# A change to a kernel

A Trainium2 kernel in Tile. Each change is traced through the code before it is run; then its result is given, and at the end why.

## The inputs

From the reference program:

~~~python
D_MODEL = 1024
BATCH = 1
SEQ = 512
DEPTH = 1
DEC_BATCH = 1
DEC_SEQ = 2048
PAST_LEN = 128
N_HEADS = 16
N_KV_HEADS = 4
HEAD_DIM = 64
ATTN_WIDTH = N_HEADS * HEAD_DIM
KV_WIDTH = N_KV_HEADS * HEAD_DIM
WINDOW = 128
BLOCK = 128
ROPE_THETA = 10000.0
POOL_WIDTH = D_MODEL
POOL_WINDOWS = (2, 4, 8, 16)
N_POOL_GROUPS = 4
POOL_GROUP = POOL_WIDTH // N_POOL_GROUPS
N_BRANCHES = 2
RMS_EPS = 1e-6
NEG_INF = -1e30
IN_WIDTH = 2 * POOL_WIDTH + 2 * ATTN_WIDTH + 2 * KV_WIDTH + N_BRANCHES * D_MODEL
kernel_name = "hybrid_pool_swa_gated_encoder"
_drawn_inputs = setup_inputs
def setup_inputs(seed: int = 0) -> dict:
    key = jax.random.key(seed)
    ks = jax.random.split(key, 12)
    f32 = jnp.float32
    nrm = lambda k, shape, s: jax.random.normal(k, shape, f32) * s
    return {
        "x_prompt": nrm(ks[0], (BATCH, SEQ, D_MODEL), 1.0),
        "x_sample": nrm(ks[1], (DEC_BATCH, DEC_SEQ, D_MODEL), 1.0),
        "norm_pre": 1.0 + nrm(ks[2], (DEPTH, D_MODEL), 0.05),
        "w_in": nrm(ks[3], (DEPTH, D_MODEL, IN_WIDTH), D_MODEL ** -0.5),
        "w_pool_group": nrm(ks[4], (DEPTH, N_POOL_GROUPS, POOL_GROUP, POOL_GROUP), POOL_GROUP ** -0.5),
        "pool_scale": 1.0 + nrm(ks[5], (DEPTH, POOL_WIDTH), 0.1),
        "w_pool_proj": nrm(ks[6], (DEPTH, POOL_WIDTH, D_MODEL), POOL_WIDTH ** -0.5),
        "attn_sink": nrm(ks[7], (DEPTH, N_HEADS), 1.0),
        "w_attn_proj": nrm(ks[8], (DEPTH, ATTN_WIDTH, D_MODEL), ATTN_WIDTH ** -0.5),
        "w_out": nrm(ks[9], (DEPTH, D_MODEL, D_MODEL), D_MODEL ** -0.5),
        "norm_post": 1.0 + nrm(ks[10], (DEPTH, D_MODEL), 0.05),
    }
def setup_inputs(seed=0):
    import zlib
    import numpy as np
    out = dict(_drawn_inputs(seed))
    spreads = {}
    factors = {'attn_sink': 8.0}
    for name, (base, spread) in spreads.items():
        noise = np.random.default_rng([zlib.crc32(name.encode()), seed]).standard_normal(out[name].shape)
        drawn = base * np.exp(spread * noise) if base else spread * noise
        out[name] = __import__('jax').numpy.asarray(drawn.astype(out[name].dtype))
    for name, factor in factors.items():
        out[name] = (out[name] * factor).astype(out[name].dtype)
    return out
~~~

## The kernel

This version passes the check below. Parts that the changes do not touch are left out, as marked.

~~~python
from contextlib import ExitStack
import numpy as np
import concourse.bass as bass
import concourse.tile as tile
from concourse import mybir
from concourse._compat import with_exitstack
F32 = mybir.dt.float32
F32R = mybir.dt.float32r
BF16 = mybir.dt.bfloat16
AF = mybir.ActivationFunctionType
ALU = mybir.AluOpType
PSUM = bass.MemoryType.PSUM
DRAM = bass.MemoryType.DRAM
D = 1024
SP, SS = 512, 2048
TOK = SP + SS
NKT = 8
TB = 512
HD = 64
NKV = 4
WIN = 128
NEG = -1e30
EPS = 1e-6
POOLW = (2, 4, 8, 16)
NPAIR = 26
BLOCKS = ((0, 768), (768, 1664), (1664, 2560))
HALF = 448
ORDER = ("M1", "M6", "M2", "M5", "M7", "M3", "M4")
WOP = {"M1": "A11", "M2": "A12", "M3": "S4", "M4": "A22", "M5": "S1", "M6": "S2", "M7": "S3"}
XOP = {"M1": "B11", "M2": "B21", "M3": "B22", "M4": "T4", "M5": "T1", "M6": "T2", "M7": "T3"}
SOPS = ("S2", "S1", "S3", "S4")
XS = ("B11", "T2", "B21", "T1", "T3", "B22", "T4")
NX = 7 * 2 * 4 * HALF
TILES = 7
S_AT, T_AT, V_AT, PERIOD = (0, 1, 3, 5), (3, 5, 8), (9, 11, 13), 12
CUTS = (28, 46, 64)
PUTS0, PUTS = (8, 14, 20, 26, 40, 44, 60, 62), (2, 5, 8, 11, 16, 20, 44, 48)
TASKS = ((62, 166), (36, 164), (36, 176))
NLATE, LATE1 = 5, 4
NW, NZ, NH, NR = 7, 6, 4, 3
@with_exitstack
def encoder(ctx, tc, a, out):
    nc = tc.nc
    V, A, G, T = nc.vector, nc.scalar, nc.gpsimd, nc.tensor
    const = ctx.enter_context(tc.tile_pool(name="const", bufs=1))
    sb = ctx.enter_context(tc.tile_pool(name="sb", bufs=1))
    ps = ctx.enter_context(tc.tile_pool(name="ps", bufs=1, space=PSUM))
    dr = ctx.enter_context(tc.tile_pool(name="dr", bufs=1, space=DRAM))
    PS = {"g": 2, "s": 3, "t": 2, "o": 1}
    def psum(tag):
        return ps.tile([128, 512], F32, tag=tag, bufs=PS[tag], name="ps_" + tag)
    def ztile(dt=F32):
        return sb.tile([128, 1024], dt, tag="z", bufs=NZ, name="z")
    def htile():
        return sb.tile([128, 512], F32, tag="h", bufs=NH, name="h")
    def utile():
        return sb.tile([128, 512], F32, tag="u", bufs=4, name="u")
    def stile():
        return sb.tile([128, 512], F32, tag="s", bufs=2, name="s")
    def rtile():
        return sb.tile([128, 1536], F32, tag="R", bufs=NR, name="R")
    def qtile(dt=F32):
        return sb.tile([128, 2048], dt, tag="Q", bufs=2, name="Q")
    def half_tile():
        return sb.tile([128, 512], F32, tag="A21", bufs=2, name="A21")
    def rope_tile():
        return sb.tile([128, 2, 896], F32, tag="rope", bufs=1, name="rope")
    def row_tile():
        return sb.tile([128, 896], F32, tag="rbc", bufs=1, name="rbc")
    def wtile():
        return sb.tile([128, 2, 512], F32R, tag="w", bufs=NW, name="w")
    def load(shape, src, tag):
        t = const.tile(shape, F32, tag=tag, name=tag)
        nc.sync.dma_start(t, src)
        return t
    def move(dst, src):
        nc.sync.dma_start(dst.bitcast(F32), src.bitcast(F32))
    def store(dst, src):
        G.dma_start(dst.bitcast(F32), src.bitcast(F32))
    def scratch(name, shape, dt=F32):
        return dr.tile(shape, dt, tag=name, bufs=1, name=name)
    def hi_lo(hi, lo, src):
        A.copy(hi, src)
        V.tensor_sub(lo, src, hi.bitcast(F32))
    arena = const.tile([128, NX], F32R, tag="arena", name="arena")
    def region(off, *shape):
        n = int(np.prod(shape))
        x = arena[:, off:off + n]
        if len(shape) == 2:
            x = x.rearrange("p (a b) -> p a b", a=shape[0])
        return x
    mhalf = const.tile([128, 8], F32, tag="mhalf", name="mhalf")
    V.memset(mhalf, -0.5)
    ones = const.tile([128, 1], F32, tag="ones", name="ones")
    V.memset(ones, 1.0)
    rcol = const.tile([128, TOK // 128], F32, tag="rcol", name="rcol")
    xrow = [scratch(f"t{s}_{k}", [128, 4 * (b - a_)]) if s else None for s, (a_, b) in enumerate(BLOCKS) for k in range(4)]
    n0 = BLOCKS[0][1]
    rawu = [scratch(f"rawu{f}", [128, n0 + 24]) for f in range(8)]
    rawg = [scratch(f"rawg{f}", [128, n0]) for f in range(8)]
    ucarry = const.tile([128, 8, 16], F32, tag="ucarry", name="ucarry")
    gcarry = const.tile([128, 8, 8], F32, tag="gcarry", name="gcarry")
    cst = {"mask": const.tile([128, 384], F32, tag="mask", name="mask")}
    wp = [scratch(f"wpool{f}", [128, 1024]) for f in range(8)]
    swd = [scratch(f"sw{p}", [128, 2048]) for p in range(NPAIR)]
    qd = [scratch(f"q{kv}", [128, 4, TOK]) for kv in range(NKV)]
    kd = scratch("k", [128, NKV, TOK])
# ... lines 108 to 114 left out
    def mm3(o, xs, ys, start, stop, more=False):
        T.matmul(o, lhsT=xs[0], rhs=ys[0], start=start, stop=False, skip_group_check=more)
        T.matmul(o, lhsT=xs[0], rhs=ys[1], start=False, stop=False, skip_group_check=more)
        T.matmul(o, lhsT=xs[1], rhs=ys[0], start=False, stop=stop, skip_group_check=more)
    class Item:
        def __init__(self, make, tiles=1):
            self.make, self.tiles, self.w = make, tiles, None
        def load(self):
            if self.w is None:
                self.w = self.make()
    def run(prog, tiles):
        order = []
        for it, f in prog:
            if it is not None and it not in order[-40:]:
                order.append(it)
        pos = {id(it): i for i, it in enumerate(order)}
        for it, f in prog:
            if it is not None:
                left = tiles
                for x in order[pos[id(it)]:]:
# ... lines 135 to 139 left out
    def fold():
        steps, fetches = [], []
        def raw_load(src, n):
            raw = (htile, utile)[n % 2 if n < 4 else 0]()
            nc.sync.dma_start(raw, src)
            return raw
        def split(raw):
            w = wtile()
            hi_lo(w[:, 0, :], w[:, 1, :], raw)
            return w
        for g in range(4):
            for half in range(2):
                hs = slice(half * 512, (half + 1) * 512)
                n, raws = 2 * g + half, []
                def fetch(g=g, hs=hs, n=n, raws=raws):
                    raws += [raw_load(x, n) for x in (a["w_pool_group"][g], a["wu_t"][2 * g, :, hs], a["wu_t"][2 * g + 1, :, hs])]
                def make(n=n, raws=raws, fetch=fetch):
                    if n < 4:
                        fetch()
                    return [split(x) for x in raws]
                fetches.append(fetch)
                it = Item(make, 3)
                st = {}
                for i in range(4):
                    def f(it=it, st=st, i=i, g=g, half=half):
# ... lines 165 to 170 left out
                        if i % 2 == 1:
# ... lines 172 to 175 left out
                            for c in range(2):
                                dst = wp[2 * g + c][:, k0 * 128:(k0 + 2) * 128].rearrange("p (r c) -> p r c", r=2)
                                store(dst, tv[:, :, c * 128:(c + 1) * 128])
                    steps.append((it, f))
        return steps, fetches
    ssqs = {}
    def first_stats(k, x):
        t0, t1 = BLOCKS[0][0] // 128, BLOCKS[0][1] // 128
        n = t1 - t0
        if k == 0:
            ssqs["a"] = row_tile()[:, 0:128 * n]
# ... lines 187 to 192 left out
        if k == 7:
# ... lines 194 to 196 left out
            ssqs[0] = sb.tile([128, 16], F32, tag="ssq", bufs=2, name="ssq")
            V.tensor_copy(ssqs[0][:, 0:n], p[:, 0:n])
    def stats_load(s, ts):
        if s not in ssqs:
            ssqs[s] = sb.tile([128, 16], F32, tag="ssq", bufs=2, name="ssq")
        res = []
        for t in ts:
            for j in range(2):
                res.append((t, j, htile()))
                nc.sync.dma_start(res[-1][2], a["x"][t * 128:(t + 1) * 128, j * 512:(j + 1) * 512])
        return res
    def stats_sum(s, xs):
        t0 = BLOCKS[s][0] // 128
        for t, j, x in xs:
            i = 8 * j + t - t0
            A.activation(x, x, AF.Square, accum_out=ssqs[s][:, i:i + 1])
    rbc = {}
    def rstd(s):
        t0, t1 = BLOCKS[s][0] // 128, BLOCKS[s][1] // 128
        n, ssq = t1 - t0, ssqs[s]
        if s > 0:
            G.tensor_add(ssq[:, 0:n], ssq[:, 0:n], ssq[:, 8:8 + n])
        G.tensor_scalar(ssq[:, 0:n], ssq[:, 0:n], 1.0 / D, EPS, op0=ALU.mult, op1=ALU.add)
        G.tensor_tensor(rcol[:, t0:t1], ssq[:, 0:n], mhalf[:, 0:n], ALU.pow)
    def prep_r(s):
        t0, t1 = BLOCKS[s][0] // 128, BLOCKS[s][1] // 128
        rbc[s] = row_tile()
        for c in range(t0, t1, 4):
            n = min(4, t1 - c)
            p = psum("t")
            for i in range(n):
                T.transpose(p[:, i * 128:(i + 1) * 128], rcol[:, c + i:c + i + 1].to_broadcast([128, 128]), cst["ident"])
            A.copy(rbc[s][:, (c - t0) * 128:(c - t0 + n) * 128], p[:, 0:n * 128])
    def normed(s, k, t):
        W = BLOCKS[s][1] - BLOCKS[s][0]
        V.scalar_tensor_tensor(t[:, 0:W], t[:, 0:W], cst["gpre"][:, k:k + 1], rbc[s][:, 0:W], ALU.mult, ALU.mult)
    def load_xt(s, k, t):
        a_, b = BLOCKS[s]
        nc.sync.dma_start(t[:, 0:b - a_], a["xt"][k, :, a_:b])
        return t
    def xop(r):
        off = XS.index(r) * 8 * HALF
        return [region(off + e * 4 * HALF, 4, HALF) for e in range(2)]
    X = {r: xop(r) for r in XS}
    def put(r, k, src):
        w = src.shape[-1]
        hi_lo(X[r][0][:, k, 0:w], X[r][1][:, k, 0:w], src)
    def first_operands():
        s = 0
        W = BLOCKS[s][1] - BLOCKS[s][0]
# ... lines 247 to 259 left out
        yield
        t1, t2 = [], []
        for k in range(4):
            normed(s, k + 4, h[k + 4])
            t1.append(utile()[:, 0:w])
            t2.append(htile()[:, 0:w])
            V.tensor_sub(t1[k], h[k][:, r], h[k][:, l])
            V.tensor_sub(t2[k], h[k + 4][:, r], t1[k])
            put("T2", k, t2[k])
        yield
# ... lines 270 to 273 left out
        for k in range(4):
            put("T1", k, t1[k])
            V.tensor_sub(h[k][:, r], h[k][:, r], h[k + 4][:, r])
        yield
# ... lines 278 to 286 left out
    PIECE = {"B11": 0, "B21": 2, "B22": 3, "T1": 4, "T2": 5, "T3": 6, "T4": 7}
    def later_load(s, k, c):
        a_, b = BLOCKS[s]
        w = (b - a_) // 2
        res = []
        for j in range(2):
            t = htile()[:, 0:w].rearrange("p (i t) -> p i t", i=2)
            nc.sync.dma_start(t, a["xt"][k + 4 * j, :, a_:b].rearrange("p (i t) -> p i t", i=2)[:, :, c * w // 2:(c + 1) * w // 2])
            res.append(t)
        return res
    def later_form(s, k, c, xs):
        x1, x2 = xs
        W = BLOCKS[s][1] - BLOCKS[s][0]
        w = W // 2
        cs = slice(c * w // 2, (c + 1) * w // 2)
        ta, tb = (htile()[:, 0:w].rearrange("p (i t) -> p i t", i=2) for _ in range(2))
        for x, i in ((x1, k), (x2, k + 4)):
            V.scalar_tensor_tensor(x, x, cst["gpre"][:, i:i + 1], rbc[s][:, 0:W].rearrange("p (i t) -> p i t", i=2)[:, :, cs], ALU.mult, ALU.mult)
        V.tensor_sub(ta[:, 0, :], x1[:, 1, :], x1[:, 0, :])
        V.tensor_sub(ta[:, 1, :], x2[:, 1, :], ta[:, 0, :])
        V.tensor_sub(tb[:, 0, :], x1[:, 1, :], x2[:, 1, :])
        V.tensor_sub(tb[:, 1, :], x2[:, 0, :], ta[:, 1, :])
        row = xrow[4 * s + k].rearrange("p (j t) -> p j t", j=8)
        store(row[:, 0, cs], x1[:, 0, :])
        for i, t in enumerate((x2, ta, tb)):
            store(row[:, 2 * i + 2:2 * i + 4, cs], t)
    pieces = {}
    def fetch_operand(s, r):
        w = (BLOCKS[s][1] - BLOCKS[s][0]) // 2
        pieces[r] = []
        for k in range(4):
            t = htile()[:, 0:w]
            nc.sync.dma_start(t, xrow[4 * s + k][:, PIECE[r] * w:(PIECE[r] + 1) * w])
            pieces[r].append(t)
    def put_operand(r):
        for k, t in enumerate(pieces.pop(r)):
            put(r, k, t)
    class Pair:
        def __init__(self, s, n, srcs):
            self.s, self.n, self.srcs = s, n, srcs
            self.R, self.S = None, {}
            self.items = {r: Item(lambda r=r: self.op(WOP[r])) for r in ORDER}
        def raw(self):
            if self.R is not None:
                return
            self.R = rtile()
            for c0, c1, src in self.srcs:
                nc.sync.dma_start(self.R[:, c0:min(c1, 1536)], src[:, 0:min(c1, 1536) - c0])
            if self.s == 0:
                self.A21 = half_tile()
                src = self.srcs[-1][2]
                nc.sync.dma_start(self.A21, src[:, src.shape[-1] - 512:])
        def sums(self):
# ... lines 340 to 342 left out
            S = self.S = {n: q[:, i * 512:(i + 1) * 512] for i, n in enumerate(SOPS)}
# ... lines 344 to 352 left out
        def op(self, n):
            self.raw()
            if n[0] == "S":
                self.sums()
            src = self.S[n] if n[0] == "S" else self.R[:, ("A11", "A12", "A22").index(n) * 512:][:, 0:512]
            w = wtile()
            hi_lo(w[:, 0, :], w[:, 1, :], src)
            return w
    def pair_steps(pair, post, slot):
        s = pair.s
        w = (BLOCKS[s][1] - BLOCKS[s][0]) // 2
        st, steps = {}, []
        tags = {"A": "g", "B": "s", "C": "o" if slot else "s"}
        def add(u, half, acc, t):
            with tc.high_priority():
                for dst, c in post.dst(u, half):
                    V.tensor_add(dst, acc[:, c], t[:, c])
            post.done(u, half)
        for r in ORDER:
            def f(r=r):
                bank = {"M1": "A", "M2": "A", "M6": "B", "M5": "B", "M3": "B", "M7": "C", "M4": "C"}[r]
                first = r in ("M1", "M6", "M7")
                if first:
                    st[bank] = psum(tags[bank])[:, 0:w]
                acc = st[bank]
                wt = pair.items[r].w
                xh, xl = X[XOP[r]]
                for k in range(4):
                    c = slice(k * 128, (k + 1) * 128)
                    mm3(acc, (wt[:, 0, c], wt[:, 1, c]), (xh[:, k, 0:w], xl[:, k, 0:w]), first and k == 0, k == 3, not first)
                if r == "M1":
                    st["s"] = stile()[:, 0:w]
                    with tc.high_priority():
                        A.copy(st["s"], acc)
                elif r == "M6":
                    st["U2"] = utile()[:, 0:w]
                    with tc.high_priority():
                        V.tensor_add(st["U2"], acc, st["s"])
                elif r == "M2":
                    post.start()
                    with tc.high_priority():
                        for dst, c in post.dst(0, 0):
                            post.first(dst, acc[:, c])
                    post.done(0, 0)
                elif r == "M5":
                    st["U4"] = utile()[:, 0:w]
                    with tc.high_priority():
                        V.tensor_add(st["U4"], acc, st["s"])
                elif r == "M7":
                    add(1, 1, acc, st["U4"])
                elif r == "M3":
                    add(0, 1, acc, st["s"])
                else:
                    add(1, 0, acc, st["U2"])
                    post.finish()
            steps.append((pair.items[r], f))
        return steps
    class Post:
        def __init__(self, s):
            self.s = s
            self.a, self.b = BLOCKS[s]
            self.W = self.b - self.a
            self.w = self.W // 2
        def start(self):
            self.z = [ztile(), ztile()]
        def dst(self, u, half):
            return [(self.z[u][:, half * self.w:(half + 1) * self.w], slice(0, self.w))]
        def first(self, dst, src):
            A.copy(dst, src)
        def done(self, u, half):
            pass
        def finish(self):
            pass
    class Gate(Post):
        def __init__(self, s, to, fs):
            super().__init__(s)
            self.to, self.fs = to, fs
        def first(self, dst, src):
            A.activation(dst, src, AF.Sigmoid)
        def done(self, u, half):
            if (u, half) != (0, 0):
                d = self.dst(u, half)[0][0]
                A.activation(d, d, AF.Sigmoid)
        def finish(self):
            for z, f in zip(self.z, self.fs):
                store(self.to[f][:, self.a:self.b], z[:, 0:self.W])
    class Silu(Post):
        def __init__(self, s, fs):
            super().__init__(s)
            self.fs = fs
        def finish(self):
            g = ztile()[:, 0:self.W]
            for z, f in zip(self.z, self.fs):
                z = z[:, 0:self.W]
                A.activation(g, z, AF.Sigmoid)
                V.tensor_mul(z, z, g)
                store(sld[f][:, self.a:self.b], z)
    rope = {}
    def load_rope(s, n):
        a_, b = BLOCKS[s]
        t = rope_tile()
        nc.sync.dma_start(t[:, :, 0:b - a_], a[n][:, :, a_:b])
        rope[0] = t
    class Rope(Post):
        def __init__(self, s, to):
            super().__init__(s)
            self.to = to
        def finish(self):
            W = self.W
            x1, x2 = (z[:, 0:W] for z in self.z)
            cs, sn = rope[0][:, 0, 0:W], rope[0][:, 1, 0:W]
            t1, t2 = ztile()[:, 0:W], ztile()[:, 0:W]
            V.tensor_mul(t1, x1, cs)
            V.tensor_mul(t2, x2, sn)
            V.tensor_sub(t1, t1, t2)
            V.tensor_mul(x2, x2, cs)
            V.tensor_mul(x1, x1, sn)
            V.tensor_add(x2, x2, x1)
            for c, (y, spare) in enumerate(((t1, t2), (x2, x1))):
                hi, lo = spare.bitcast(F32R), y.bitcast(F32R)
                hi_lo(hi, lo, y)
                for e, z in enumerate((hi, lo)):
                    rows = slice((2 * e + c) * 32, (2 * e + c + 1) * 32)
                    for h in range(4):
                        store(self.to[rows, h, self.a:self.b], z[32 * h:32 * h + 32, :])
    class Values(Post):
        def tr_steps(self):
            steps = []
            n = self.W // 128
            for c in range(0, n, 2):
                def f(c=c):
                    m = min(2, n - c)
                    p = psum("t")
                    for i in range(m):
                        for u in range(2):
                            T.transpose(p[:, i * 256 + u * 128:i * 256 + (u + 1) * 128], self.z[u][:, (c + i) * 128:(c + i + 1) * 128], cst["ident"])
                    src = p.rearrange("p (i h d) -> p i h d", i=2, h=4)
                    for i in range(m):
                        vt = htile().bitcast(F32R).rearrange("p (h d) -> p h d", h=4)
                        hi_lo(vt[:, :, 0:64], vt[:, :, 64:128], src[:, i, :, :])
                        store(vd[:, :, self.a // 128 + c + i, :], vt)
                steps.append(f)
            return steps
    class Pool(Post):
        def __init__(self, s, f):
            super().__init__(s)
            self.f = f
            self.last = self.b == TOK
        def start(self):
            super().start()
            u = self.z[0]
            if self.s == 0:
                V.memset(u[:, 0:16], 0.0)
                V.memset(u[:, 16 + SP:24 + SP], 0.0)
            else:
                V.tensor_copy(u[:, 0:16], ucarry[:, self.f, :])
                V.tensor_copy(self.z[1][:, 0:8], gcarry[:, self.f, :])
            self.n = 16 + self.W + (8 if self.s == 0 or self.last else 0)
            if self.last:
                V.memset(u[:, 16 + self.W:24 + self.W], 0.0)
        def dst(self, u, half):
            t0 = half * self.w
            if u == 1:
                return [(self.z[1][:, 8 + t0:8 + t0 + self.w], slice(0, self.w))]
            cuts = [t0, t0 + self.w]
            if self.s == 0 and t0 < SP < t0 + self.w:
                cuts.insert(1, SP)
            return [(self.z[0][:, c + 16 + (8 if self.s == 0 and c >= SP else 0):][:, 0:d - c], slice(c - t0, d - t0)) for c, d in zip(cuts, cuts[1:])]
        def finish(self):
            f, s, W, n = self.f, self.s, self.W, self.n
            u, g = self.z
            V.tensor_copy(ucarry[:, f, :], u[:, 16 + W + (8 if s == 0 else 0) - 16:16 + W + (8 if s == 0 else 0)])
            if s > 0 or f >= NLATE:
                self.silu()
                V.tensor_copy(gcarry[:, f, :], g[:, W:W + 8])
                self.pool()
                return
            sg = sb.tile([128, 8], F32, tag="sg", bufs=2, name="sg")
# ... lines 531 to 534 left out
        def silu(self):
            f, W, g = self.f, self.W, self.z[1]
            self.t = [ztile()]
            sg = self.t[0][:, 0:W]
            z = g[:, 8:8 + W]
            A.activation(sg, z, AF.Sigmoid)
            V.scalar_tensor_tensor(z, z, cst["pscale"][:, f:f + 1], sg, ALU.mult, ALU.mult)
        def pool(self):
            f, s, W, n = self.f, self.s, self.W, self.n
            u, g = self.z
            m = n - 16
            edges = [(8, 0), (SP, 1), (SP + 16, 0)] if s == 0 else [(m - 8, 1)] if self.last else []
            x = pool_mean(f // 2, u, m, self.t, ztile, edges)
            for xo, go, c, t in [(8, 8, SP, 0), (SP + 16, SP + 8, W - SP - 8, SP)] if s == 0 else [(0, 0, m, self.a - 8)]:
                V.tensor_mul(x[:, xo:xo + c], x[:, xo:xo + c], g[:, go:go + c])
                store(pbd[f][:, t:t + c], x[:, xo:xo + c])
    def pool_mean(k, u, m, tmp, more, edges):
        w = POOLW[k]
        x, c0, st = u, 8 - w // 2, 1
        while st < w:
            c = m + w - 2 * st
            if len(tmp) < 2 and st > 1:
                tmp.append(more())
            d = tmp[0] if x is not tmp[0] else tmp[1]
            V.tensor_add(d[:, 0:c], x[:, c0:c0 + c], x[:, c0 + st:c0 + st + c])
            x, c0, st = d, 0, 2 * st
        for o, e in edges:
            G.tensor_mul(x[:, o:o + 8], x[:, o:o + 8], cst["edge"][:, k, e, :])
            G.tensor_scalar(x[:, o:o + 8], x[:, o:o + 8], float(w), None, op0=ALU.mult)
        V.scalar_tensor_tensor(x[:, 0:m], x[:, 0:m], 1.0 / w, u[:, 8:8 + m], ALU.mult, ALU.subtract)
        return x
    LATE = (
# ... lines 567 to 569 left out
    def late_load(f, j):
        m0, m1, g0, g1 = LATE[j][:4]
        u, g = htile(), htile()
        nc.sync.dma_start(u[:, 0:m1 - m0 + 16], rawu[f][:, m0:m1 + 16])
        nc.sync.dma_start(g[:, 0:g1 - g0], rawg[f][:, g0:g1])
        return u, g
    def late_pool(f, j, ug):
        u, g = ug
        m0, m1, g0, g1, edges, parts = LATE[j]
        tmp = [htile()]
        z, sg = g[:, 0:g1 - g0], tmp[0][:, 0:g1 - g0]
        A.activation(sg, z, AF.Sigmoid)
        V.scalar_tensor_tensor(z, z, cst["pscale"][:, f:f + 1], sg, ALU.mult, ALU.mult)
        x = pool_mean(f // 2, u, m1 - m0, tmp, htile, edges)
        for xo, go, c, t in parts:
            V.tensor_mul(x[:, xo:xo + c], x[:, xo:xo + c], g[:, go:go + c])
            store(pbd[f][:, t:t + c], x[:, xo:xo + c])
    def phase1():
        prog = []
        fs, fold_raws = fold()
        fold0 = [fs[4 * k][0] for k in range(4)]
        forming = first_operands()
        xs0 = {}
        n0 = BLOCKS[0][1] // 128
        def first():
            cst["ident"] = load([128, 128], a["ident"], "ident")
            cst["gpre"] = load([128, NKT], a["norm_pre"], "gpre")
            next(forming)
            for k in range(4):
                fold0[k].load()
            pairs[0].raw()
            pairs[1].raw()
            next(forming)
            rstd(0)
        def second():
            prep_r(0)
            next(forming)
        def third():
            next(forming)
        def consts():
            cst["pscale"] = load([128, NKT], a["pool_scale"], "pscale")
            cst["edge"] = load([128, 4, 2, 8], a["edge"], "edge")
        def src(i):
            return [(0, 2048, a["w_h"][i])]
        def psrc(f):
            return [(0, 1024, wp[f]), (1024, 2048, a["w_pg"][f])]
        pairs, posts = [], []
        for s in range(len(BLOCKS)):
            specs = [(0, src(0), Rope(s, kd)), (1, src(1), Values(s))]
            for kv in range(NKV):
                g = {
                    "q": (2 + kv, src(2 + kv), Rope(s, qd[kv])),
                    "ag": (6 + kv, src(6 + kv), Silu(s, (2 * kv, 2 * kv + 1))),
                    "ga": (10 + kv, src(10 + kv), Gate(s, gad, (2 * kv, 2 * kv + 1))),
                    "gp": (14 + kv, src(14 + kv), Gate(s, gpd, (2 * kv, 2 * kv + 1))),
                }
                for j in range(2):
                    g[f"u{j}"] = (18 + 2 * kv + j, psrc(2 * kv + j), Pool(s, 2 * kv + j))
                specs += [g[x] for x in (("q", "ag", "u0", "gp", "u1", "ga") if kv < 3 else ("q", "u0", "ag", "u1", "gp", "ga"))]
            pairs += [Pair(s, n, sr) for n, sr, _ in specs]
            posts += [x for _, _, x in specs]
        def fetch_weights(upto):
            for x in pairs[:upto + 1]:
                x.raw()
            for x in pairs[:upto]:
                if x.s > 0:
                    x.sums()
        def form_next():
            next(forming)
        hooks = {}
        def hook(s, i, j, f):
            hooks.setdefault((s, i, j), []).append(f)
        tasks = [[], [], []]
        def task(s, load, form):
            box = {}
            tasks[s].append((lambda: box.update(x=load()), lambda: form(box["x"])))
        for s in range(len(BLOCKS)):
            hook(s, 1, 6, lambda s=s: load_rope(s, "rope_q"))
            for (i, j), f in zip(((2, 2), (2, 4), (3, 0), (3, 3)), posts[NPAIR * s + 1].tr_steps()):
                hook(s, i, j, f)
            if s + 1 == len(BLOCKS):
                continue
            t0, t1 = BLOCKS[s + 1][0] // 128, BLOCKS[s + 1][1] // 128
            for t in range(t0, t1, 2):
                ts = range(t, min(t + 2, t1))
                def stats(x, s=s, last=t + 2 >= t1):
                    stats_sum(s + 1, x)
                    if last:
                        rstd(s + 1)
                task(s, lambda s=s, ts=ts: stats_load(s + 1, ts), stats)
            for k in range(4):
                for c in range(2):
                    def form(x, s=s, k=k, c=c):
                        if k + c == 0:
                            prep_r(s + 1)
                        later_form(s + 1, k, c, x)
                    task(s, lambda s=s, k=k, c=c: later_load(s + 1, k, c), form)
            hook(s, NPAIR - 3, 6, lambda s=s: fetch_operand(s + 1, XOP[ORDER[0]]))
            for j, r in enumerate(ORDER):
                hook(s, NPAIR - 1, j, lambda r=r: put_operand(XOP[r]))
                if j < 6:
                    hook(s, NPAIR - 1, j, lambda s=s, r=ORDER[j + 1]: fetch_operand(s + 1, XOP[r]))
        for i in range(2 * NLATE):
            f, j = i // 2, i % 2
            task(1 if i < LATE1 else 2, lambda f=f, j=j: late_load(f, j), lambda x, f=f, j=j: late_pool(f, j, x))
        ap_keys = [k for k in swp if k[0] == "w_ap"]
        for u in range(0, 16, 2):
            task(2, lambda u=u: [split_load(k) for k in ap_keys[u:u + 2]], lambda x: [split_form(*y) for y in x])
        hook(0, 3, 0, lambda: nc.sync.dma_start(cst["mask"], a["mask"]))
        last = NPAIR - 1
        for k in range(4):
            hook(2, last - 1, 0, lambda k=k: pre["load"](k))
        for j, i in ((2, 0), (4, 1), (6, 2)):
            hook(2, last, j, lambda i=i: early_raws(i))
        for j, ks in ((3, (0, 1)), (4, (2, 3)), (5, (4, 5)), (6, (6, 7))):
            for k in ks:
                hook(2, last, j, lambda k=k: pre["form"](k))
                if k < 4:
                    hook(2, last, j, lambda k=k: pre["load"](k + 4))
        for j in range(5):
            hook(0, 1, j, form_next)
        hook(0, 1, 6, consts)
        prog.append((None, first))
        prog += fs[0:2]
        prog.append((None, second))
        prog += fs[2:16]
        prog.append((None, third))
        for s in range(len(BLOCKS)):
            prog.append((None, lambda s=s: load_rope(s, "rope_k")))
            seq = []
            for i in range(NPAIR):
                edge = i < 2 or i >= NPAIR - 2
                steps = pair_steps(pairs[NPAIR * s + i], posts[NPAIR * s + i], i % 2)
                for j in range(7):
                    seq.append((2 * j + (i % 2 if i < 2 else 7 * i if not edge else 14 * NPAIR + i % 2), i, j, steps[j]))
            t0, t1 = TASKS[s]
            n = len(tasks[s])
            for k, (begin, form) in enumerate(tasks[s]):
                t = t0 + (t1 - t0) * k / n
                seq.append((t, None, 0, begin))
                seq.append((t + 0.6 * (t1 - t0) / n, None, 0, form))
            for _, i, j, x in sorted(seq, key=lambda v: v[0]):
                if i is None:
                    prog.append((None, x))
                    continue
                prog.append(x)
                if j == 0 and i not in (0, NPAIR - 2):
                    last = NPAIR * s + i + (1 if i in (1, NPAIR - 1) else 2)
                    prog.append((None, lambda last=last: fetch_weights(last)))
                prog += [(None, f) for f in hooks.get((s, i, j), [])]
                if s == 0 and j == 2 and i in (4, 5, 6, 7):
                    prog += fs[4 * i:4 * i + 4]
                if s == 0 and j == 3 and i in (3, 4, 5, 6):
                    prog.append((None, fold_raws[i + 1]))
        return prog
    def split_load(key):
        h = htile()
        n, u, j = key
        nc.sync.dma_start(h, a[n][u, j] if n == "w_out" else a[n][u, :, j * 512:(j + 1) * 512])
        return h, swp[key]
    pre = {"raws": {}}
    def early_raws(i):
        t, n, k = (rtile(), 3, 3 * i) if i < 3 else (qtile(), 4 if i == 3 else 3, 4 * i - 3)
        for j in range(n):
            u, half = divmod(k + j, 2)
            r = t[:, j * 512:(j + 1) * 512]
            nc.sync.dma_start(r, a["w_pp"][u, :, half * 512:(half + 1) * 512])
            pre["raws"]["w_pp", u, half] = r
    def split_form(h, dst):
        t = htile()
        hi, lo = t.bitcast(F32R), h.bitcast(F32R)
        hi_lo(hi, lo, h)
        for e, x in enumerate((hi, lo)):
            store(dst[:, e, :], x)
    SETS = [(region(o, 8, 512), region(o + 4096, 8, 512)) for o in (8192, 0)]
    QT = [region(16384 + i * 2048, 4, 512) for i in range(2)]
    KT = [[region(20480 + i * 1536 + e * 768, 768) for e in range(2)] for i in range(2)]
    VT = [region(23552 + i * 768, 6, 128) for i in range(2)]
    def phase2():
        def constants():
            cst["sink"] = load([128, 16], a["attn_sink"].partition_broadcast(128), "sink")
            cst["nsink"] = const.tile([128, 16], F32, tag="nsink", name="nsink")
            V.tensor_scalar(cst["nsink"], cst["sink"], -1.0, None, op0=ALU.mult)
            cst["gpost"] = [half_tile() for _ in range(2)]
            for j in range(2):
                nc.sync.dma_start(cst["gpost"][j], a["norm_post"][j * 512:(j + 1) * 512].partition_broadcast(128))
        abd = [[scratch(f"ab{n}_{f}", [128, TB]) for f in range(8)] for n in range(5)]
        m1d = [[scratch(f"m1{n}_{f}", [128, TB]) for f in range(8)] for n in range(5)]
        blocks = [("prompt", SP, 0, 0)] + [("sample", SS, t, SP + t) for t in range(0, SS, TB)]
        fresh = {k for k in swp if k[0] != "w_ap"}
        def weights(key):
            w = wtile()
            if key in fresh:
                fresh.remove(key)
                h, dst = (pre["raws"].pop(key), swp[key]) if key in pre["raws"] else split_load(key)
                hi_lo(w[:, 0, :], w[:, 1, :], h)
                store(dst, w)
            else:
                move(w, swp[key])
            return w
        def unit(name, u, post, mov, pre):
            st, steps = {}, []
            for half in range(2):
                it = Item(lambda half=half: weights((name, u, half)))
                for i in range(4):
                    def f(it=it, i=i, k=half * 4 + i):
                        if k == 0:
                            st["p"] = psum("g")
                            pre()
                        c = slice(i * 128, (i + 1) * 128)
                        mm3(st["p"], (it.w[:, 0, c], it.w[:, 1, c]), (mov[0][:, k, :], mov[1][:, k, :]), k == 0, k == NKT - 1)
                        if k == NKT - 1:
                            post(st["p"])
                    steps.append((it, f))
            return steps
        def fetch(src, g0):
            t = utile()
            nc.sync.dma_start(t, src[:, g0:g0 + TB])
            return t
        def put_set(n, k, src):
            t = htile()
            nc.sync.dma_start(t, src)
            hi_lo(SETS[n][0][:, k, :], SETS[n][1][:, k, :], t)
        first_puts = {}
        def first_load(k):
            first_puts[k] = htile()
            nc.sync.dma_start(first_puts[k], pbd[k][:, 0:TB])
        def first_form(k):
            hi_lo(SETS[1][0][:, k, :], SETS[1][1][:, k, :], first_puts.pop(k))
        pre.update(load=first_load, form=first_form)
        def puts(st, srcs):
            return [lambda k=k: put_set(st, k, srcs(k)) for k in range(NKT)]
        def at(steps, extra, where=None):
            where = where or [len(steps) * i // len(extra) for i in range(len(extra))]
            res = []
            for i, x in enumerate(steps):
                res += [(None, f) for f, j in zip(extra, where) if j == i]
                res.append(x)
            return res
        def pp_puts(n, st):
            return puts(st, lambda k: pbd[k][:, blocks[n][3]:blocks[n][3] + TB])
        def ap_puts(n, st):
            return puts(st, lambda k: abd[n][k])
        def pp(n, st):
            g0 = blocks[n][3]
            steps = []
            for f in range(8):
                x = {}
                def pre(f=f, x=x):
                    x["g"] = fetch(gpd[f], g0)
                def post(p, f=f, x=x):
                    V.tensor_mul(x["g"], x["g"], p)
                    store(m1d[n][f], x["g"])
                steps += unit("w_pp", f, post, SETS[st], pre)
            return steps
        def ap(n, st, mt):
            g0 = blocks[n][3]
            steps = []
            for f in range(8):
                x = {}
                def pre(f=f, x=x):
                    x["g"], x["m"] = fetch(gad[f], g0), fetch(m1d[n][f], 0)
                def post(p, f=f, x=x):
                    V.tensor_mul(x["g"], x["g"], p)
                    V.tensor_add(x["g"], x["g"], x["m"])
                    hi_lo(SETS[mt][0][:, f, :], SETS[mt][1][:, f, :], x["g"])
                steps += unit("w_ap", f, post, SETS[st], pre)
            return steps
        def out_phase(n, mt, tail):
            seq, S, T0, g0 = blocks[n]
            y = out[seq]
            og = {}
            def evac(half, t, acc):
                i = 2 * t + half
                if not og:
                    og["so"] = sb.tile([128, 8], F32, tag="so", bufs=2, name="so")
# ... lines 846 to 854 left out
                with tc.high_priority():
                    A.activation(o, acc, AF.Square, accum_out=so[:, i:i + 1])
                    V.tensor_mul(o, acc, cst["gpost"][half])
                ss = og.get(("ss", t))
                if half == 0:
                    og[t] = o
                    ss = og["ss", t] = sb.tile([128, 4], F32, tag="ss", bufs=8, name="ss")
# ... lines 862 to 866 left out
                G.tensor_tensor(ss[:, 2:3], ss[:, 1:2], mhalf[:, 0:1], ALU.pow)
                for j, z in enumerate((og[t], o)):
                    c = slice(j * 512, (j + 1) * 512)
                    V.scalar_tensor_tensor(xs[:, c], z, ss[:, 2:3], xs[:, c], ALU.mult, ALU.add)
                    if tail and t == 3:
                        store(y[rows, c], xs[:, c])
                if not (tail and t == 3):
                    store(y[rows, :], xs)
            steps, accs = [], {}
            late_w = {}
            for half in range(2):
                late = half == 1 and tail
                def make(u, half=half, late=late):
                    key = "w_out", half, u
                    if not late:
                        return weights(key)
                    w = SETS[1 - mt]
                    for e in range(2):
                        move(w[e][:, u, :], swp[key][:, e, :])
                    return w
                items = [Item(lambda u=u, make=make: make(u)) for u in range(NKT)]
                lead = 0 if late else NKT - 2
                order = [(u, t) for u in range(lead) for t in range(4)] + [(u, t) for t in range(4) for u in range(lead, NKT)]
                for u, t in order:
                    def f(it=items[u], u=u, t=t, half=half, late=late):
                        if half == 1 and u == 2 and t % 2 == 0:
                            q = qtile()
                            for j in range(2):
# ... lines 895 to 901 left out
                        if u == NKT - 1:
                            evac(half, t, accs[t])
                    steps.append((items[u], f))
            return steps
        kvt = {}
        def fetch_kv(n, kv):
            seq, S, T0, g0 = blocks[n]
            first, last = T0 == 0, T0 + TB == S
            lo, hi = (g0 if first else g0 - 128), (g0 + TB if last else g0 + TB + 128)
            c = hi - lo
            i = (4 * n + kv) % 2
# ... lines 913 to 923 left out
        def attn_group(n, kv, b):
            seq, S, T0, g0 = blocks[n]
            first, last = T0 == 0, T0 + TB == S
            kb0 = 1 if first and b == 0 else 0
            kb1 = 2 if last and b == 3 else 3
            nk = (kb1 - kb0) * 128
            base = 0 if first else 1
# ... lines 931 to 934 left out
            def scores(h):
                def f():
                    st = kvt[n, kv]
                    mask, sink, nsink = cst["mask"], cst["sink"], cst["nsink"]
                    if h == 0:
                        x["P"] = rtile()
                        for k in ("nm", "l", "e"):
                            x[k] = sb.tile([128, 4], F32, tag=k, bufs=3, name=k)
# ... lines 943 to 946 left out
                    H = 4 * kv + h
# ... lines 948 to 951 left out
                    P = x["P"][:, h * 384:(h + 1) * 384]
                    A.activation(P[:, 0:nk], s, AF.Exp, bias=nm[:, h:h + 1], scale=-1.0, accum_out=l[:, h:h + 1])
                    pr.append(P)
                    if h == 3:
                        G.tensor_add(e, nm, sink[:, 4 * kv:4 * kv + 4])
# ... lines 957 to 965 left out
                    if h == 3:
                        if b == 1 and kv < 3:
                            fetch_kv(n, kv + 1)
                        elif b == 1 and n + 1 < len(blocks):
                            fetch_kv(n + 1, 0)
                return f
            def trans(i):
                def f():
                    tp = psum("t")
                    for h in range(4):
                        T.transpose(tp[:, h * 128:(h + 1) * 128], pr[h][:, i * 128:(i + 1) * 128], cst["ident"])
                    if i % 2 == 0:
                        x["pt"] = qtile(F32R).rearrange("p (i e t) -> p i e t", i=2, e=2)
                    pts[i] = x["pt"][:, i % 2]
                    with tc.high_priority():
                        hi_lo(pts[i][:, 0, :], pts[i][:, 1, :], tp)
                return f
# ... lines 983 to 1009 left out
        def grid(groups):
            slots = [None] * (PERIOD * (len(groups) + 2))
            def put(i, f):
                while slots[i] is not None:
                    i += 1
                slots[i] = f
            for n, (s, t, v) in enumerate(groups):
                for i in range(4):
                    put(PERIOD * n + S_AT[i], s[i])
                for i in range(len(t)):
                    put(PERIOD * (n + 1) + T_AT[i], t[i])
                    put(PERIOD * (n + 1) + V_AT[i], v[i])
            return slots
        def mix(steps, slots):
            res, n, done = [], len(slots), 0
            for i, s in enumerate(slots):
                if s is not None:
                    res.append((None, s))
                upto = len(steps) * (i + 1) // n
                res += steps[done:upto]
                done = upto
            return res
        slots = grid([attn_group(n, kv, b) for n in range(5) for kv in range(NKV) for b in range(4)])
        cuts = [0] + [PERIOD * g + 2 for g in CUTS] + [len(slots)]
        prog = [(None, lambda: early_raws(3)), (None, constants), (None, lambda: early_raws(4))]
        for n in range(4):
            x, y = n % 2, 1 - n % 2
            if n == 0:
                first = pp(0, 1)
                prog += first[:8] + [(None, lambda: fetch_kv(0, 0))] + first[8:24]
                fill = at(first[24:], pp_puts(1, 0)) + at(pp(1, 0), ap_puts(0, 1), PUTS0) + ap(0, 1, 0)
            else:
                fill = at(pp(n + 1, x), ap_puts(n, y), PUTS) + ap(n, y, x)
            if n > 0:
                prog += fill[:10]
                fill = fill[10:]
            prog += mix(fill, slots[cuts[n]:cuts[n + 1]])
            prog += at(out_phase(n, x, False), pp_puts(n + 2, y) if n < 3 else ap_puts(4, y))
        prog += ap(4, 0, 1)
        prog += out_phase(4, 1, True)
        return prog
    with tc.manual_schedule(engines={T.engine}):
        run(phase1() + phase2(), TILES)
def _tables():
# ... lines 1054 to 1057 left out
    sc = np.float32(HD ** -0.5)
    rope_k = np.stack([np.concatenate([c.T] * 4, axis=0), np.concatenate([s.T] * 4, axis=0)], axis=1)
    rope_q = rope_k * sc
    rel = np.arange(128)[:, None] - (np.arange(384)[None, :] - WIN)
    mask = np.where(np.abs(rel) <= WIN, 0.0, NEG).astype(np.float32)
    edge = np.zeros((4, 2, 8), np.float32)
    for g, w in enumerate(POOLW):
        for i in range(8):
            edge[g, 0, i] = np.float32(1.0) / np.float32(min(i, w // 2) + w // 2)
            edge[g, 1, i] = np.float32(1.0) / np.float32(w // 2 + min(w // 2, 8 - i))
    edge = np.broadcast_to(edge, (128, 4, 2, 8))
    return {"rope_k": rope_k, "rope_q": rope_q, "mask": mask, "edge": edge, "ident": np.eye(128, dtype=np.float32)}
def _units(w):
    n = w.shape[1] // 128
    return np.ascontiguousarray(w.reshape(NKT, 128, n, 128).transpose(2, 1, 0, 3)).reshape(n, 128, 1024)
def _pair(x, y):
    return np.concatenate([x, y[:, 512:], y[:, :512]], axis=1)
def kernel(**inputs):
# ... lines 1076 to 1107 left out
    aps = {k: nc.dram_tensor("in_" + k, v.shape, mybir.dt.from_np(v.dtype), kind="ExternalInput").ap() for k, v in arrays.items()}
    outs = {
        "prompt": nc.dram_tensor("out_prompt", (SP, D), F32, kind="ExternalOutput").ap(),
        "sample": nc.dram_tensor("out_sample", (SS, D), F32, kind="ExternalOutput").ap(),
# ... lines 1112 to 1117 left out
~~~

## The check

Each version is built for the chip and then run in the instruction-level simulator with its race detector on. The run must end, and the outputs must be finite and agree with the reference within bounds. A version can fail by a data race, a semaphore race, a deadlock, NaN or inf, wrong values, a read of memory that it has not written, or a refusal by the build. The simulator fills memory that was never written with NaN and refuses most reads of bytes that still belong to an earlier tile. Tile gives a tile its slot at its first write; tiles of one tag take their slots in the order in which the code first writes them, while other ready work may be reordered; a deadlock over slots is found when the kernel is built.

## Change 1, to the kernel above

~~~diff
--- before.py
+++ after.py
@@ -664,11 +664,6 @@
                             prep_r(s + 1)
                         later_form(s + 1, k, c, x)
                     task(s, lambda s=s, k=k, c=c: later_load(s + 1, k, c), form)
-            hook(s, NPAIR - 3, 6, lambda s=s: fetch_operand(s + 1, XOP[ORDER[0]]))
-            for j, r in enumerate(ORDER):
-                hook(s, NPAIR - 1, j, lambda r=r: put_operand(XOP[r]))
-                if j < 6:
-                    hook(s, NPAIR - 1, j, lambda s=s, r=ORDER[j + 1]: fetch_operand(s + 1, XOP[r]))
         for i in range(2 * NLATE):
             f, j = i // 2, i % 2
             task(1 if i < LATE1 else 2, lambda f=f, j=j: late_load(f, j), lambda x, f=f, j=j: late_pool(f, j, x))
@@ -694,33 +689,43 @@
         prog.append((None, second))
         prog += fs[2:16]
         prog.append((None, third))
+        seq = []
+        def when(s, i, j):
+            return 7 * (NPAIR * s + i) + 2 * j if s + i > 1 or i > 1 else 2 * j + i
         for s in range(len(BLOCKS)):
-            prog.append((None, lambda s=s: load_rope(s, "rope_k")))
-            seq = []
+            begin = when(s, 0, 0)
+            seq.append((begin - 0.5, None, None, 0, lambda s=s: load_rope(s, "rope_k")))
             for i in range(NPAIR):
-                edge = i < 2 or i >= NPAIR - 2
                 steps = pair_steps(pairs[NPAIR * s + i], posts[NPAIR * s + i], i % 2)
                 for j in range(7):
-                    seq.append((2 * j + (i % 2 if i < 2 else 7 * i if not edge else 14 * NPAIR + i % 2), i, j, steps[j]))
+                    seq.append((when(s, i, j), s, i, j, steps[j]))
             t0, t1 = TASKS[s]
             n = len(tasks[s])
-            for k, (begin, form) in enumerate(tasks[s]):
-                t = t0 + (t1 - t0) * k / n
-                seq.append((t, None, 0, begin))
-                seq.append((t + 0.6 * (t1 - t0) / n, None, 0, form))
-            for _, i, j, x in sorted(seq, key=lambda v: v[0]):
-                if i is None:
-                    prog.append((None, x))
-                    continue
-                prog.append(x)
-                if j == 0 and i not in (0, NPAIR - 2):
-                    last = NPAIR * s + i + (1 if i in (1, NPAIR - 1) else 2)
-                    prog.append((None, lambda last=last: fetch_weights(last)))
-                prog += [(None, f) for f in hooks.get((s, i, j), [])]
-                if s == 0 and j == 2 and i in (4, 5, 6, 7):
-                    prog += fs[4 * i:4 * i + 4]
-                if s == 0 and j == 3 and i in (3, 4, 5, 6):
-                    prog.append((None, fold_raws[i + 1]))
+            for k, (load_, form) in enumerate(tasks[s]):
+                t = begin + t0 + (t1 - t0) * k / n
+                seq.append((t, None, None, 0, load_))
+                seq.append((t + 0.6 * (t1 - t0) / n, None, None, 0, form))
+            if s + 1 < len(BLOCKS):
+                seq.append((when(s, NPAIR - 3, 6) + 0.1, None, None, 0, lambda s=s: fetch_operand(s + 1, XOP[ORDER[0]])))
+                for j, r in enumerate(ORDER):
+                    t = when(s, NPAIR - 1, j) + 3.1
+                    seq.append((t, None, None, 0, lambda r=r: put_operand(XOP[r])))
+                    if j < 6:
+                        seq.append((t, None, None, 0, lambda s=s, r=ORDER[j + 1]: fetch_operand(s + 1, XOP[r])))
+        for _, s, i, j, x in sorted(seq, key=lambda v: v[0]):
+            if i is None:
+                prog.append((None, x))
+                continue
+            prog.append(x)
+            at = NPAIR * s + i
+            if j == 0 and at > 0:
+                last = at + (1 if at == 1 else 2)
+                prog.append((None, lambda last=last: fetch_weights(last)))
+            prog += [(None, f) for f in hooks.get((s, i, j), [])]
+            if s == 0 and j == 2 and i in (4, 5, 6, 7):
+                prog += fs[4 * i:4 * i + 4]
+            if s == 0 and j == 3 and i in (3, 4, 5, 6):
+                prog.append((None, fold_raws[i + 1]))
         return prog
     def split_load(key):
         h = htile()
~~~

### Trace

1. The diff, hunk by hunk.
   - Hunk 1 removes the per-block hooks for `fetch_operand` at (s, 23, 6) and for `put_operand`/`fetch_operand` at (s, 25, j). They touch tag "h", the X regions of `arena` and the `xrow` scratch.
   - Hunk 2a moves `seq` out of the block loop and adds `when(s, i, j)`, a global time for each pair step. This decides the PE order and so the use of PSUM tags "g", "s" and "o".
   - Hunk 2b moves `load_rope(s, "rope_k")` (tag "rope", one buffer) to time `begin - 0.5`, with `begin = when(s, 0, 0)`.
   - Hunk 2c offsets the tasks by `begin`.
   - Hunk 2d adds the operand fetches and puts as timed entries, at `when(s, 23, 6) + 0.1` and `when(s, 25, j) + 3.1`.
   - Hunk 2e runs one global sort and calls `fetch_weights(last)` with `at = NPAIR * s + i`.

2. Put times in the intended layout, for s=0 to s=1. Pair 25 of block 0 has step j at 7·25+2j = 175+2j, so M1 is at 175 and M4 at 187. The put of operand j falls at 178.1+2j. Were block 1's pair 0 at 7·26 = 182, its M1 would come after the first put at 178.1, and its step j at 182+2j would follow the put at 178.1+2j. Pair 24 uses operand j at 168+2j and pair 25 at 175+2j, both before that put. The layout is sound provided pair 26 really sits at 182.

3. Does `when` give 182? The line is `return 7 * (NPAIR * s + i) + 2 * j if s + i > 1 or i > 1 else 2 * j + i`.
   - (0,0,j): 0 > 1 is false, giving 2j.
   - (0,1,j): 1 > 1 is false, giving 2j+1.
   - (0,2,0): true, giving 14.
   - (1,0,j): s + i = 1, so 1 > 1 is false, and i > 1 is false. The result is 2j + 0.
   - (1,1,0): 2 > 1 is true, giving 7·27 = 189.
   - (2,0,0): true, giving 364.
   Block 1's first pair, pair 26, therefore gets times 0, 2, ..., 12, the same as pair 0. Step 2's proviso does not hold.

4. The sorted order at the start. The sort is stable and keyed on time only; block 0's entries are appended before block 1's.
   - -0.5: `load_rope(0)`, then `load_rope(1)`, since `begin` is 0 for both.
   - 0: pair 0 M1, then pair 26 M1.
   - 1: pair 1 M1.
   - 2: pair 0 M6, pair 26 M6.
   - 3: pair 1 M6.
   - 4: pair 0 M2, pair 26 M2.
   - 5: pair 1 M2.
   Three pairs are now in flight together, where the earlier code had two.

5. PSUM tag "g" under that order. `PS = {"g": 2, "s": 3, "t": 2, "o": 1}` gives two slots. The lines `first = r in ("M1", "M6", "M7")` and `st[bank] = psum(tags[bank])[:, 0:w]` take a new tile of "g" at each M1, because `tags["A"]` is "g" for both values of `slot`. M2 uses the same tile: the bank map has "M1": "A", "M2": "A", and M2 accumulates into it with `first` false. After M2, `post.first(dst, acc[:, c])` reads it. The tile is thus live from its pair's M1 until after its pair's M2.
   - Pair 0 M1 takes g slot 0, live until after time 4.
   - Pair 26 M1 takes g slot 1, live until after time 4.
   - Pair 1 M1, at time 1, needs a third tile of "g".
   The fold steps use PSUM too, but all of fs[0:16] precede these steps in the program, so they only free slots earlier and add none.

6. Could the scheduler let pair 0's M2 overtake pair 1's M1? The call is `with tc.manual_schedule(engines={T.engine})`, so the tensor engine's instructions keep the order of `prog`. Pair 1's M1 matmul is the first write to its tile and waits for a slot. Slot 0 comes free only after pair 0's M2, which is behind that matmul on the same engine. Slot 1 comes free only after pair 26's M2, also behind it. The Trainium skill states that matmuls start and complete in program order. The wait forms a cycle: pair 1 M1, slot of "g", release after M2, PE order behind pair 1 M1.

7. Did the old order avoid this? There, block 0's first two pairs alone were interleaved (2j + i%2) and `prog` was filled per block, so at most two tiles of "g" were live at a time. In the later layout a pair's M1 (7p) and M2 (7p+4) fall before the next pair's M1 (7p+7), which fits in two slots. Only the misplaced pair 26 raises the count to three.

8. What else follows from time 0 for pair 26?
   - Rope: `rope[0]` ends as block 1's rope_k table when `Rope(0, kd).finish` runs, so block 0's keys would be turned by the wrong angles.
   - Operands: pair 26 has w = 448 but the X regions hold block 0's operands, with w = 384. The matmul reads `xh[:, k, 0:448]`; no printed put writes columns 384 to 447 before it. Part of `first_operands` is left out.
   - Weights: at `at = 26`, `fetch_weights(28)` calls `raw()` on pairs up to 28, at program position 0. Pairs 16, 18, 21 and 23 read `wp[4]` to `wp[7]`, whose stores come from fs[16:32], placed at pairs 4 to 7. These reads precede their writes in the code. Tag "R" has three buffers, so those loads stand far behind slots held by pairs 0, 1 and 26.
   - Tasks of block 1 start at 36 instead of 218, mixed with block 0's stats.

9. Which of these is met first? Slots are assigned while the kernel is built, before any value or NaN can be seen in simulation. R tiles are written in code order, so pair 16's load needs pairs 2 to 15 to have loaded, and pair 5 onward needs pair 2's matmuls at 14 and later, which PE never reaches past pair 1's M1. The early reads of `wp` are therefore not reached in the schedule, unless tracing itself objects to a read before any write, which the printed lines do not settle.

10. Weighing. The slot cycle on "g" is certain on every schedule, since PE order is fixed, and it is found at the build. The unwritten reads, the wrong rope table and the stale operands would come later. The forecast is a deadlock over PSUM slots, caused by `s + i > 1` being false for s=1, i=0; a refused read of unwritten memory is the next likeliest outcome.

Verdict before the run: it deadlocks (chance of passing: 2 in 100).

### Result

The version deadlocked.

~~~text
DeadlockException: Deadlock detected!
Tile A21_684 (needed by I-685, InstDMACopy from kernel.py::338) is waiting for a slot of tag 'A21' (without tag= or offset=, a tile's tag is its name) of pool 'sb' (bufs=2); all of that tag's slots are held by A21_386, A21_680.
Tile rope_1222 (needed by I-1223, InstDMACopy from kernel.py::454) is waiting for a slot of tag 'rope' (without tag= or offset=, a tile's tag is its name) of pool 'sb' (bufs=1); all of that tag's slots are held by rope_626.
Tile Q_633 (needed by I-634, InstTensorTensor from kernel.py::348) is waiting for a slot of tag 'Q' (without tag= or offset=, a tile's tag is its name) of pool 'sb' (bufs=2); all of that tag's slots are held by Q_553, Q_628.
Tile R_678 (needed by I-679, InstDMACopy from kernel.py::334) is waiting for a slot of tag 'R' (without tag= or offset=, a tile's tag is its name) of pool 'sb' (bufs=3); all of that tag's slots are held by R_380, R_384, R_545.
Tile ps_g_791 (needed by I-792, InstMatmult from kernel.py::116) is waiting for a slot of tag 'g' of pool 'ps' (bufs=2); all of that tag's slots are held by ps_g_645, ps_g_663.
If the tiles on a line above must be live at the same time, raise bufs= for their tag or give some of them another tag.
  line 1118, in kernel: with _tile.TileContext(nc) as tc:
~~~

## Trying a fix

Steps 3 to 6 found this fault. In the message, `ps_g_791` is pair 1's M1 tile, wanted by matmul I-792, and `ps_g_645` and `ps_g_663` are those of pairs 0 and 26. The repair tried here places every pair of a later block on the 7-step grid.

~~~diff
--- before.py
+++ after.py
@@ -692,5 +692,5 @@
         seq = []
         def when(s, i, j):
-            return 7 * (NPAIR * s + i) + 2 * j if s + i > 1 or i > 1 else 2 * j + i
+            return 7 * (NPAIR * s + i) + 2 * j if s > 0 or i > 1 else 2 * j + i
         for s in range(len(BLOCKS)):
             begin = when(s, 0, 0)
~~~

Pair 26 moves to 182 and `begin` of block 1 with it, so at most two tiles of "g" are live and the rope table and tasks follow their block. The main risk is tag "h" late in block 2: `pre["load"]` at 532 takes four slots while the last `split_form` at 536 still needs new ones. The `pre["form"]` calls wait only for pair 77's matmuls and free them, so this should pass. Chance of passing: 84 in 100.

The patched version gave wrong values.

~~~text
output 0 (1, 512, 1024): relative error 1.026e-06 (under 2e-2 is asked for); farthest at (0, 423, 692): -1.9280149936676025 for -1.9280060529708862
output 1 (1, 2048, 1024): relative error 9.686e-02 (under 2e-2 is asked for); farthest at (0, 1280, 35): 2.5811076164245605 for 0.8825674057006836
~~~

### A second try, on top of the first

The first fault is gone: the build passed, and a fault it hid shows. Output 0 is right to 1.026e-06, output 1 is off by 9.686e-02. `when` also spreads the first two pairs of blocks 1 and 2. Pair 27, the `Values` pair, runs M4 at 189 + 12 = 201, and `add(1, 0, ...)` there first fills `z[1]` columns 0 to 447. The first `tr_steps` hook, (2, 2), falls at 196 + 4 = 200 and transposes columns 0 to 255, so it reads what an earlier tile left in the slot. Block 2 does the same for tokens 1664 to 1919, which are sample rows 1152 to 1407 and hold the reported 1280. Block 0 keeps 13 before 18. A repair must put the first transposes after M4: hook (2, 3) is at 202, while (2, 4) at 204 already follows.

~~~diff
--- before.py
+++ after.py
@@ -646,5 +646,5 @@
         for s in range(len(BLOCKS)):
             hook(s, 1, 6, lambda s=s: load_rope(s, "rope_q"))
-            for (i, j), f in zip(((2, 2), (2, 4), (3, 0), (3, 3)), posts[NPAIR * s + 1].tr_steps()):
+            for (i, j), f in zip(((2, 3), (2, 4), (3, 0), (3, 3)), posts[NPAIR * s + 1].tr_steps()):
                 hook(s, i, j, f)
             if s + 1 == len(BLOCKS):
~~~

All four transposes of each `Values` pair now follow its M4, at 202, 204, 203 or later, and 209, so they wait for the final `z`. The tiles of tag "z" are still released at (3, 3), so their count at any step hardly changes, and tags "t" and "h" see the same requests one step later. The other hooks that depend on pair 0 or 1, such as `load_rope` at (1, 6), already follow what they need. A second stale read is the remaining risk, and a small one. Chance of passing: 93 in 100.

The patched version passed the check.

The pass bears out both causes: deadlock gone after the first edit, output 1 right after the second; the patched version was not run on a chip. Both faults are cured and the global schedule stays. Block 0's first transposes also move, from 18 to 20, which its 13 did not need; that hook could be moved for `s > 0` alone. "wait only for pair 77's matmuls" is false: the forms also wait for their `pbd` loads. "All four transposes of each `Values` pair" and the release at (3, 3) hold for blocks 1 and 2 only: block 0 is six tiles of 128 wide, so it has three transpose steps, now at 20, 22 and 21, and its "z" tiles are released after (2, 4).

## Why change 1 failed

The rule is slot counts against fixed PE order, from the code and the message: a matmul that waits for a PSUM slot must not stand, on the tensor engine, ahead of the matmuls whose end would free one. Before the change, `prog` was filled block by block, so times that restarted at 0 in each block could not mix its pairs with another block's.

The second rule is from Tile's dependency tracking: a read is ordered after the writes that precede it in the code, and after no later one. A hook placed ahead of the write it needs therefore takes whatever the bytes hold, unless the simulator refuses the read, as it does most reads of bytes that still belong to an earlier tile. The old order protected the transposes in every block: its `i < 2` interleaving put pair 1's M4 at 13, relative to the block, and hook (2, 2) at 18.

On a chip. The build stops while the instructions are being ordered, so no program exists and nothing reaches a chip.

The trace in hindsight. The forecast was right. Steps 3 to 6 decided it, and the message confirms the third "g" tile. Step 7 is false in "block 0's first two pairs alone were interleaved": the old key `14 * NPAIR + i % 2` also interleaved pairs 24 and 25, and did so in every block. Two pairs at a time still holds.

Step 8's later faults were not run by themselves; all follow from time 0, and the patched version lacks them. It leans on left-out `first_operands` for columns 384 to 447. The trace missed the fault in the `Values` transposes, which the first try's wrong values showed and the second try mended. Step 2's "The layout is sound" therefore holds for the operand puts alone.

To carry over. When per-block step keys become one global time function, evaluate it at the first pair of every block, and count the PSUM tiles live between the first and last matmul of each pair against the tag's slots. Also check that hooks tied to step positions still follow the write they read.
